# A change to a kernel

A Trainium2 kernel in Tile. Each change is traced through the code before it is run; then its result is given, and at the end why.

## The inputs

From the reference program:

~~~python
D_MODEL = 1024
BATCH = 1
SEQ = 256
DEPTH = 1
CTX_LEN = 256
GRID_W = 64
POOL_WINDOWS = (2, 4, 8, 16)
POOL_GROUPS = len(POOL_WINDOWS)
POOL_GROUP_DIM = 128
POOL_WIDTH = POOL_GROUPS * POOL_GROUP_DIM
GLA_HEADS = 4
GLA_DK = D_MODEL // 2
GLA_DV = D_MODEL
GLA_HK = GLA_DK // GLA_HEADS
GLA_HV = GLA_DV // GLA_HEADS
GLA_GATE_RANK = 16
GLA_GATE_NORMALIZER = 16.0
GLA_CHUNK = 64
N_BRANCHES = 2
IN_WIDTHS = (POOL_WIDTH, GLA_DK, GLA_DK, GLA_DV, GLA_DV, N_BRANCHES * D_MODEL, 2 * GLA_GATE_RANK)
IN_SPLITS = tuple(int(s) for s in np.cumsum(IN_WIDTHS)[:-1])
D_IN = int(sum(IN_WIDTHS))
N_GROUPS = 4
EXPERTS_PER_GROUP = 8
N_EXPERTS = N_GROUPS * EXPERTS_PER_GROUP
TOP_K_IN_GROUP = 2
D_EXPERT = D_MODEL // 2
MOD_CHUNKS = 6
EPS = 1e-6
DEPTH_2 = 2
CHUNK = 64
RMS_EPS = 1e-6
DN_WIDTH = D_MODEL // 2
DN_DHEAD = 128
DN_HEADS = DN_WIDTH // DN_DHEAD
DN_CONV = 4
SA_WIDTH = D_MODEL // 4
SA_DHEAD = 64
SA_HEADS = SA_WIDTH // SA_DHEAD
SA_DKV = SA_DHEAD
IDX_HEADS = 4
def setup_inputs(seed=0):
    out = dict(first_inputs(seed))
    for name, value in second_inputs(seed + 1).items():
        if name != "x":
            out[name + "_2"] = value
    return out
def setup_inputs(seed=0):
    import zlib
    import numpy as np
    out = dict(_drawn_inputs(seed))
    spreads = {}
    factors = {'router_grp_b': 8.0,
     'router_exp_b': 4.342,
     'hg_lb_2': 8.0,
     'hg_norm_2': 10.397,
     'gla_onorm_g': 2.914,
     'dn_norm_2': 5.892,
     'g_ffn_post_2': 3.044}
    for name, (base, spread) in spreads.items():
        noise = np.random.default_rng([zlib.crc32(name.encode()), seed]).standard_normal(out[name].shape)
        drawn = base * np.exp(spread * noise) if base else spread * noise
        out[name] = jnp.asarray(drawn.astype(out[name].dtype))
    for name, factor in factors.items():
        out[name] = (out[name] * factor).astype(out[name].dtype)
    return out
~~~

## The kernel

This version passes the check below. Parts that the changes do not touch are left out, as marked.

~~~python
import contextlib
import itertools
import numpy as _np
import concourse.bass as bass
import concourse.tile as tile
from concourse import mybir
F32 = mybir.dt.float32
F32R = mybir.dt.float32r
BF16 = mybir.dt.bfloat16
I32 = mybir.dt.int32
AF = mybir.ActivationFunctionType
OP = mybir.AluOpType
AX = mybir.AxisListType
P = 128
S = 256
D = 1024
KJ = D // P
# ... lines 18 to 22 left out
def _consts():
    i = _np.arange(P)
    a, b = i[:, None], i[None, :]
    same = (a // 64) == (b // 64)
    c = {}
    c["ident"] = (a == b)
    c["tri"] = same & (a <= b)
    c["ones"] = _np.ones((P, P))
# ... lines 31 to 33 left out
    for w, name in zip((2, 4, 8, 16), ("band0", "band1", "band2", "band3")):
        t = _np.arange(64)
        lo, hi = _np.clip(t - w // 2, 0, 64), _np.clip(t + w // 2, 0, 64)
        s = _np.arange(64)[:, None]
        m = ((s >= lo[None]) & (s < hi[None])) / (hi - lo)[None].astype(_np.float32) - _np.eye(64)
# ... lines 39 to 53 left out
class K:
# ... lines 55 to 60 left out
    def c(self, name):
        k = _CI[name]
        t, k = ((self.cst, k) if k < N_CONST1 else (self.cstb, k - N_CONST1) if k < N_CONST2
                else (self.cst2, k - N_CONST2))
        return t[:, k * P:(k + 1) * P]
    def wtile(self):
        return self.wst.tile([P, 2048], F32, name="w", tag="w")
    def slot(self, tag):
# ... lines 69 to 72 left out
        return self.wtile() if tag == "w" else self.t8("w8", tag) if tag in self.n8 else self.mw(tag)
    def load(self, dst, src):
        return self.nc.sync.dma_start(dst, src)
# ... lines 76 to 79 left out
    def bk(self, user="dense"):
        return self.bank(next(self.rings[user]))
# ... lines 82 to 85 left out
    def level(self, k, order=None):
        tc = self.tc
        kept = tc.cur_priority
        tc.cur_priority = self.levels.get(k, self.base + 40000 * (order or self.now).index(k))
# ... lines 90 to 92 left out
    def rsq(self, v, scale=1.0, tag=""):
        V, pool = self.nc.vector, self.sml
        n = v.shape[-1]
        k2 = -_np.sign(scale) * (abs(scale) / 2) ** (1 / 3)
# ... lines 97 to 99 left out
        V.tensor_scalar(t.bitcast(I32), v.bitcast(I32), 1, None, op0=OP.logical_shift_right)
# ... lines 101 to 117 left out
    def sums(self, x, tag):
        ss = self.sml.tile([P, 2], F32, name="pss", tag=f"pss{tag}", bufs=2)
# ... lines 120 to 122 left out
        self.nc.vector.tensor_scalar(v, ss[:, 0:1], ss[:, 1:2], D * EPS, op0=OP.add, op1=OP.add)
        return v
    normed0, first = None, []
    def diag(self, r, first=None):
        dg = self.sml.tile([P, P], F32, name="dg", tag="dg", bufs=2)
        ins = self.nc.vector.tensor_scalar(dg, self.c("ident"), r, None, op0=OP.mult).ins
# ... lines 129 to 132 left out
    def split(self, hi, lo, src):
        self.nc.scalar.copy(hi, src)
        with self.tc.issue_after(self.normed0) if self.normed0 else contextlib.nullcontext():
            self.nc.vector.tensor_sub(lo, src, hi.bitcast(F32))
    def hl(self, shape):
        hi = self.spl.tile([P, 1024], F32R, name="whi", tag="whi")
        lo = self.spl.tile([P, 1024], F32R, name="wlo", tag="wlo")
        n = shape[0] * shape[1]
        return [t[:, :n].rearrange("p (j c) -> p j c", j=shape[0]) for t in (hi, lo)]
    def mm(self, out, l, r, start=True, stop=True):
        return self.nc.tensor.matmul(out, l, r, start=start, stop=stop, skip_group_check=True)
# ... lines 144 to 147 left out
    def dense(self, view, pieces, X, evac, tokens=False, blocks=((0, P), (P, P)), apart=False, slot="w"):
        width = sum(n for _, n in pieces)
# ... lines 150 to 152 left out
        for c0, n in pieces:
            self.load(w[:, :, o:o + n], view[:, :, c0:c0 + n])
            o += n
        if not isinstance(X, list):
            X = [X]
        accs = [self.bk() for _ in X]
        def mms(a, xh, xl, hi, lo, j0):
            for n in range(2):
                for j in range(4):
                    k = j0 + j
                    first, last = k == 0 and n == 0, k == kj - 1
                    if tokens:
                        ts = slice(n * P, (n + 1) * P)
                        self.mm3(a[:, n * S:n * S + width], xh[:, k, ts], xl[:, k, ts], hi[:, j, :], lo[:, j, :],
                                 first, last)
                    else:
                        s0, m = blocks[n]
                        self.mm3(a[:m, n * S:(n + 1) * S], hi[:, j, s0:s0 + m], lo[:, j, s0:s0 + m],
                                 xh[:, k, :], xl[:, k, :], first, last)
        parts = []
        for j0 in range(0, kj, 4):
            hi, lo = self.hl((4, width))
            self.split(hi, lo, w[:, j0:j0 + 4, :])
            if apart:
                parts.append((hi, lo, j0))
            else:
                for a, (xh, xl) in zip(accs, X):
                    mms(a, xh, xl, hi, lo, j0)
# ... lines 181 to 185 left out
    def build(self):
        tc, nc = self.tc, self.nc
        with (tc.tile_pool(name="const", bufs=1) as self.cp,
# ... lines 189 to 191 left out
              tc.tile_pool(name="ps", bufs=1, space=bass.MemoryType.PSUM) as self.psA):
            self.cst = self.cp.tile([P, N_CONST1 * P], F32, name="cst")
            self.x = self.cp.tile([P, 2, D], F32, name="x")
# ... lines 195 to 198 left out
            else:
                self.load(self.cst, self.i["consts"][:, :N_CONST1 * P])
                self.load(self.x, self.i["x"][0].rearrange("(t p) d -> p t d", t=2))
                self.ring(pre=(0, 1, 2, 3))
                with tc.tile_pool(name="v2t", bufs=1) as tp:
# ... lines 204 to 208 left out
            else:
# ... lines 210 to 213 left out
                self.load(self.out[0].rearrange("(t p) d -> p t d", t=2), self.x)
    n8 = dict(C=2, X=2, V=2, K=1, S=1)
    order1 = ("g3 h0 ga v3 start pb v2 h1 u1 v0 g0 v1 u0 m lr1 q1 k0 g2 g1 lr0 k1 h2 h3 la end q0").split()
    x_at, apart1 = 1, True
    emit1 = ("m m lr0 m lr1 q1 m v0 v1 k0 m q0 la g0 m m g1 h0 k1 v2 h1 m v3 m m m m u0 g3 m ga0 ga1 m g2 ga2 ga3 "
             "u1 h2 pb2 m h3 pb1 pb3 ga4 ga5 ga6 pb0 m ga7").split()
# ... lines 220 to 223 left out
    def block1(self):
        tc = self.tc
        with (tc.tile_pool(name="p8", bufs=1) as self.p8,
              tc.tile_pool(name="b1c", bufs=1) as self.b1p):
            self.ring(dense=(0, 1, 2), h0=(3, 4), h1=(5, 6), la=(3, 4, 5, 6), mod=(7,), out=(3, 4, 5, 6), pre=(0, 1, 2))
            with tc.tile_pool(name="g1", bufs=1) as self.gp:
# ... lines 230 to 235 left out
    def mod_tile(self, ci, j, ps, w, sm_):
        wv = self.i["w_mod"][0].rearrange("(p j) c -> p j c", j=KJ)
        self.load(w, wv[:, j, ci * 2048:(ci + 1) * 2048])
        for g in range(4):
            self.mm(ps[32 * g:32 * g + 32, :], sm_[:, j, :], w[:, g * 512:(g + 1) * 512], j == 0, j == KJ - 1)
    def mod_cols(self, msb):
        ps = self.bk("pre")
        out = ps[:, :32].rearrange("p (j n w) -> p j n w", n=2, w=2)
        cols = self.c("ident").rearrange("k (n h r) -> k h n r", n=2, h=2)
        for j in range(KJ):
            for h in range(2):
                self.mm(out[64 * h:64 * h + 64, j], msb.rearrange("k (q j) -> k j q", j=KJ)[:, j, :], cols[:, h, :, 0:2])
        return out
    def mod_row(self, msb, g0, dst, scale):
        V = self.nc.vector
        hi, lo = (a[:, 0, :] for a in self.hl((1, 512)))
        self.split(hi, lo, msb)
        for h in range(2):
            r = 32 * (g0 + h)
            ps = self.bk("pre")
            l = self.idr[:, r:r + 1].to_broadcast([P, P])
            self.mm(ps, l, hi, True, False)
            self.mm(ps, l, lo, False, True)
            d = dst[:, h * 512:(h + 1) * 512]
            V.tensor_tensor(d, ps, d, op=OP.add)
            if scale != 1.0:
                V.tensor_scalar(d, d, scale, None, op0=OP.mult)
    def mixer1(self):
        nc, i, gp, bp = self.nc, self.i, self.gp, self.b1p
        V = nc.vector
        T = lambda name, shape, dt=F32, tag=None, bufs=1: gp.tile([P, *shape], dt, name=name, tag=tag or name, bufs=bufs)
        h3 = lambda t: t.rearrange("p (j t) -> p j t", t=S)
        L = lambda k: self.level(k, self.order1)
        with L("start"):
            cT, n1g, mb = T("cT", (2, KJ)), T("n1g", (KJ,)), T("mb", (2, KJ))
            ld = nc.scalar.dma_start
            ld(cT[:, 0, :], i["c"][0].rearrange("(p j) -> p j", j=KJ))
            ld(cT[:, 1, :], i["c_ctx"].rearrange("(p j) -> p j", j=KJ))
            ctx = self.t8("ctx", "S").rearrange("p (t d) -> p t d", t=2)
            self.load(ctx, i["ctx"][0].rearrange("(t p) d -> p t d", t=2))
            ld(self.cst, i["consts"][:, :N_CONST1 * P])
            rows = gp.tile([16, P], F32, name="rows")
            V.memset(rows, 0.0)
            l3 = lambda n, dt=F32: T(n, (512,), dt, tag="la", bufs=8)[:, :384].rearrange("p (j c) -> p j c", j=KJ)
            wl = l3("wl")
            V.memset(wl, 0.0)
            sm_, sg_ = T("sm_", (KJ, 32)), T("sg_", (2, KJ))
            V.memset(sm_, 0.0)
            wv = i["w_in"][0].rearrange("(p j) c -> p j c", j=KJ)
            self.table = nc.scalar.preload_act_table_set("natural_log_exp_and_others").ins
            with self.tc.issue_after(self.table):
                nc.scalar.activation(sg_, cT, AF.Exp, scale=-1.0)
            ld = nc.gpsimd.dma_start
            ld(n1g, i["norm1_g"][0].rearrange("(p j) -> p j", j=KJ))
            ld(mb, i["b_mod"][0, :2 * D].rearrange("(w p j) -> p w j", p=P, j=KJ))
            for d in range(2):
                ld(wl[:, :, 32 * d:32 * d + 16], wv[:, :, 5632 + 16 * d:5648 + 16 * d])
            ld(rows[0:4, :], i["gla_ab_f"][0].rearrange("(r c) -> r c", c=P))
            ld(rows[4:8, :], i["gla_ab_b"][0].rearrange("(r c) -> r c", c=P))
            ld(rows[8:12, :], i["pool_scale"][0].rearrange("(r c) -> r c", c=P))
            a2 = gp.tile([48, 512], F32, name="a2")
# ... lines 297 to 300 left out
            V.tensor_tensor(sm_[:, :, 0:2].rearrange("p j w -> p w j"), cT, sg_, op=OP.mult)
            psm = self.bk("mod")
            for j in range(KJ):
                self.mod_tile(0, j, psm, self.slot("XXCCKwwX"[j]), sm_)
                if j == self.x_at:
                    self.load(self.x, i["x"][0].rearrange("(t p) d -> p t d", t=2))
# ... lines 307 to 311 left out
            for x in (ctx, self.x):
                o = h3(self.t8("nT", "V"))
                for t in range(2):
                    dg = self.diag(self.rsq(self.sums(x[:, t, :], ""), D ** 0.5))
                    for j0 in (0, 4):
                        ps = self.bk("pre")
                        for j in range(4):
                            self.mm(ps[:, j * P:(j + 1) * P],
                                    x[:, t, :].rearrange("p (f j) -> p j f", j=KJ)[:, j0 + j, :], dg)
                        nc.scalar.copy(o[:, j0:j0 + 4, t * P:(t + 1) * P], ps.rearrange("p (j t) -> p j t", j=4))
                nT.append(o)
            msb = T("msb", (512,))
            late = nc.scalar.copy(msb, psm).ins
            later = []
            gq = lambda *a: later.append(a)
            onc = T("onc", (KJ,))
            for q in range(4):
                gq(onc[32 * q:32 * q + 32, :], i["gla_onorm_g"][0].rearrange("(p j) -> p j", j=KJ))
            self.cstb = bp.tile([P, (N_CONST2 - N_CONST1) * P], F32, name="cstb")
            gq(self.cstb, i["consts"][:, N_CONST1 * P:N_CONST2 * P])
            mc = self.mod_cols(msb)
# ... lines 333 to 335 left out
            wj = lambda n: mc[:, :, n, :].rearrange("p j w -> p w j")
            bc = lambda a: a[:, None, :].to_broadcast([P, 2, KJ])
# ... lines 338 to 341 left out
            for w, n, tag in ((1, nT[0], "C"), (0, nT[1], "X")):
                hi, lo = (h3(self.t8(m, tag, F32R)) for m in ("ah", "al"))
                for j in range(0, KJ, 2):
                    for q, eng in ((j, nc.scalar), (j + 1, V)):
                        a, b = A[:, w, q:q + 1], B[:, w, q:q + 1]
                        if eng is V:
                            V.tensor_scalar(n[:, q, :], n[:, q, :], a, b, op0=OP.mult, op1=OP.add)
                        else:
                            eng.activation(n[:, q, :], n[:, q, :], AF.Identity, scale=a, bias=b)
                    self.split(hi[:, j:j + 2, :], lo[:, j:j + 2, :], n[:, j:j + 2, :])
                CX.append((hi, lo))
            self.idr = T("idr", (P,), F32R)
            col = T("col", (16,))
            with self.tc.issue_after(late):
                nc.scalar.copy(self.idr, self.c("ident"))
                ps = self.bk("pre")
                nc.tensor.transpose(ps[:, :16], rows, self.c("ident")[:16, :16])
                V.tensor_copy(col, ps[:, :16])
        C, X = CX
        kall = self.t8("kall", "K").rearrange("p (h w t) -> p h w t", h=4, w=2)
        qT = T("qT", (4, S))
        vc, vx = (self.t8(n, "V").rearrange("p (t c) -> p t c", t=2) for n in ("vc", "vx"))
        sg = self.t8("sg", "S").rearrange("p (t c) -> p t c", t=2)
        lrT = gp.tile([48, 512], F32, name="lrT")
        G = dict(lrT=lrT, a2=a2, col=col, kall=kall, qT=qT, vc=vc, vx=vx, sg=sg, T=T, la={})
        wlh, wll = (l3(n, F32R) for n in ("wlh", "wll"))
        psl = self.bk()
        def lr(w):
            if w == 0:
                with self.tc.issue_after(late):
                    self.split(wlh, wll, wl)
            ah, al = CX[w]
            ts = slice(w * S, (w + 1) * S)
# ... lines 375 to 377 left out
        def k(n):
            def ev(*a):
                for w in range(2):
                    nc.scalar.copy(kall[:, 2 * n:2 * n + 2, w, :], a[w])
# ... lines 382 to 384 left out
        def v(n):
            def ev(*a):
                V.tensor_copy(vc[:, :, n * S:(n + 1) * S], a[0])
                nc.scalar.copy(vx[:, :, n * S:(n + 1) * S], a[1])
            self.dense(wv, [(1536 + 256 * n, 256)], [C, X], ev, tokens=True)
        def th(out, a, x):
            t = T("th", (2, S), bufs=2)
            with self.tc.issue_after(self.last_ln):
                nc.scalar.activation(t, a, AF.Tanh, scale=0.5)
# ... lines 394 to 400 left out
        def ga(n):
            if n % 4 == 0:
                gates.append(h3(self.t8("gate", "C")))
# ... lines 404 to 408 left out
        def u(n):
            uN, pT = T("uN", (2, S)), T("pT", (2, S))
# ... lines 411 to 415 left out
            nc.scalar.copy(pT, h3(ps))
            ps = self.bk()
            for b in range(2):
                self.mm(ps[:, b * S:(b + 1) * S], pw[:, 2 * n + b, :], pT[:, b, :])
# ... lines 420 to 429 left out
        g1b = bp.tile([P, D], F32, name="g1b")
        self.g2b = bp.tile([P, D], F32, name="g2b")
        AB2 = bp.tile([P, 2, KJ], F32, name="AB2")
        self.A2, self.B2 = AB2[:, 0, :], AB2[:, 1, :]
        n2g = T("n2g", (KJ,))
        gq(n2g, i["norm2_g"][0].rearrange("(p j) -> p j", j=KJ))
        for d, c0 in ((g1b, 2 * D), (self.g2b, 5 * D)):
            gq(d, i["b_mod"][0:1, c0:c0 + D].to_broadcast([P, D]))
        for n, c0 in ((1, 3 * D), (0, 4 * D)):
            gq(AB2[:, n, :], i["b_mod"][0, c0:c0 + D].rearrange("(p j) -> p j", j=KJ))
        self.rw, self.rb = bp.tile([P, KJ, 36], F32, name="rw"), bp.tile([P, 36], F32, name="rb")
        gq(self.rw[:, :, :4], i["router_grp_w"][0].rearrange("(p j) c -> p j c", j=KJ))
        gq(self.rw[:, :, 4:], i["router_exp_w"][0].rearrange("(p j) c -> p j c", j=KJ))
        gq(self.rb[:, :4], i["router_grp_b"].to_broadcast([P, 4]))
        gq(self.rb[:, 4:], i["router_exp_b"].to_broadcast([P, N_EXP]))
        mods = itertools.count()
        md = {}
        def cols(dst, mc, n):
            V.tensor_tensor(dst, mc[:, :, n, 0], dst, op=OP.add)
        def m():
            n = next(mods)
            ci, j = 1 + n // KJ, n % KJ
            if j == 0:
                md["ps"] = self.bk("mod")
            self.mod_tile(ci, j, md["ps"], self.wtile(), sm_)
            if j == KJ - 1:
                s = T("msb", (512,))
                nc.scalar.copy(s, md["ps"])
                if ci == 1:
                    self.mod_row(s, 0, g1b, 1.0)
                    cols(self.B2, self.mod_cols(s), 1)
                else:
                    self.mod_row(s, 2, self.g2b, 1.0)
                    cols(self.A2, self.mod_cols(s), 0)
                    V.scalar_tensor_tensor(self.A2, self.A2, 1.0, n2g, op0=OP.add, op1=OP.mult)
        steps = dict(k=k, q=q, v=v, g=g, ga=ga, u=u, pb=pb, lr=lr, m=m, h=lambda h: self.gla_head(h, G),
                     la=lambda: [self.gla_decay(h, d, G) for h in range(4) for d in range(2)])
        for e in self.emit1:
            name, n = e.rstrip("0123456789"), e[len(e.rstrip("0123456789")):]
            with L(e if e in self.order1 else name):
                steps[name](*([int(n)] if n else []))
                if e == "k0":
                    for a in later:
                        self.load(*a)
        with L("end"):
            self.router()
        with L("end"):
            oh, ol = (h3(self.t8(n, "V", F32R)) for n in ("oh", "ol"))
            for j0 in range(0, KJ, 2):
                ps = self.bk("out")
                for j in range(2):
                    for t in range(2):
                        nc.tensor.transpose(ps[:, j * S + t * P:j * S + (t + 1) * P],
                                            sg[:, t, :].rearrange("p (f j) -> p j f", j=KJ)[:, j0 + j, :], self.c("ident"))
# ... lines 484 to 488 left out
        self.gates, self.g1b = gates, g1b
        return oh, ol
    def mixer1_out(self, oh, ol):
        nc, i = self.nc, self.i
        V = nc.vector
        h3 = lambda t: t.rearrange("p (j t) -> p j t", t=S)
        gates = self.gates
        with self.level("end", self.order1):
            mh, ml = (h3(self.t8(n, "X", F32R)) for n in ("mh", "ml"))
            gv_ = i["w_gla_br"][0].rearrange("(p j) c -> p j c", j=KJ)
            for n in range(4):
                s = slice(2 * n, 2 * n + 2)
# ... lines 501 to 511 left out
            def mm(t, k, hi, lo):
                ts = slice(t * P, (t + 1) * P)
                for n in range(2):
                    cs = slice(n * 512, (n + 1) * 512)
                    self.last_mm = self.mm3(ys[t][n], mh[:, k, ts], ml[:, k, ts], hi[:, 0, cs], lo[:, 0, cs], k == 0, k == KJ - 1).ins
            late = []
            for q in range(0, KJ, 2):
                w = self.slot(self.slots_o[q // 2]).rearrange("p (j c) -> p j c", j=2)
                self.last_load = self.load(w, wv[:, q:q + 2, :]).ins
                if q in self.fetch_o and "moe" in self.stages:
                    self.wfetch(1)
                for j in range(2):
                    k = q + j
                    hi, lo = (a[:, j:j + 1, :] for a in (self.xh, self.xl)) if q == 2 else self.hl((1, D))
                    self.split(hi, lo, w[:, j:j + 1, :])
                    mm(0, k, hi, lo)
                    if q in (0, 4):
                        mm(1, k, hi, lo)
                    else:
                        late.append((1, k, hi, lo))
            for t in range(2):
# ... lines 533 to 535 left out
                for n in range(2):
                    cs = slice(n * 512, (n + 1) * 512)
                    V.tensor_tensor(ys[t][n], ys[t][n], self.g1b[:, cs], op=OP.mult)
                    self.x_done = V.tensor_tensor(self.x[:, t, cs], self.x[:, t, cs], ys[t][n], op=OP.add).ins
    def gla_decay(self, h, d, G):
        nc, T = self.nc, G["T"]
        V = nc.vector
        ps = self.bk("la")
# ... lines 544 to 546 left out
        nc.scalar.activation(tmp, ps, AF.Abs, bias=b)
        V.tensor_scalar(la, ps, b, 0.0, op0=OP.add, op1=OP.min)
        with self.tc.issue_after(self.table):
            nc.scalar.activation(tmp, tmp, AF.Exp, scale=-1.0)
        self.last_ln = nc.scalar.activation(tmp, tmp, AF.Ln, bias=1.0).ins
        V.tensor_tensor(la, la, tmp, op=OP.subtract)
        G["la"][h, d] = la
    def gla_head(self, h, G):
        nc, T = self.nc, G["T"]
        V = nc.vector
        bk = lambda: self.bk(f"h{h % 2}")
        c3 = lambda t: t.rearrange("p (n t) -> p n t", t=64)
        kh, qh, vc, vx, sg = G["kall"][:, h], G["qT"][:, h, :], G["vc"], G["vx"], G["sg"]
        hs = slice(h * S, (h + 1) * S)
        qd, ki, st = [], [], [{}, {}]
        for d in range(2):
            la = G["la"][h, d]
            p = la if d == 0 else T("scan", (512,), tag="scan", bufs=2)
            rem = T("rem", (512,), tag="rem", bufs=2)
            V.tensor_tensor_scan(p, self.m1, la, 0.0, op0=OP.mult, op1=OP.add)
            last = c3(p[:, S:])[:, :, 63:64]
            dec = T("dec", (4,), bufs=4)
            nc.scalar.activation(dec[:, :, None], last, AF.Exp, scale=1.0 / 16)
            lb = last.to_broadcast([P, 4, 64])
# ... lines 571 to 579 left out
            nc.scalar.activation(rem, rem, AF.Exp, scale=1.0 / 16)
            V.tensor_tensor(rem, rem, kh.rearrange("p w t -> p (w t)"), op=OP.mult)
            nc.scalar.activation(qe, cum, AF.Exp, scale=1.0 / 16)
            V.tensor_tensor(qe, qe, qh, op=OP.mult)
            nc.scalar.activation(ke, cum, AF.Exp, scale=-1.0 / 16)
            V.tensor_tensor(ke, ke, kh[:, 1, :], op=OP.mult)
            qd.append(qe)
            ki.append(ke)
            ps = bk()
            for t in range(4):
                nc.tensor.transpose(ps[:, t * P:(t + 1) * P], rem[:, t * P:(t + 1) * P], self.c("ident"))
            kr = T("krN", (512,), bufs=3)
            nc.scalar.copy(kr, ps)
            ps = bk()
            for t in range(2):
                self.mm(ps[:, :S], kr[:, t * P:(t + 1) * P], vc[:, t, hs], t == 0, t == 1)
            s = T("st", (S,), bufs=10)
            nc.scalar.copy(s, ps[:, :S])
            order = (0, 1, 2, 3) if d == 0 else (3, 2, 1, 0)
            for n in order:
                st[d][n] = s
                if n == order[-1]:
                    break
                ps = bk()
                r = slice(64 * (n % 2), 64 * (n % 2) + 64)
                self.mm(ps[:, :S], kr[r, (2 + n // 2) * P:(3 + n // 2) * P], vx[r, n // 2, hs])
                s2 = T("st", (S,), bufs=10)
                V.scalar_tensor_tensor(s2, s, dec[:, n:n + 1], ps[:, :S], op0=OP.mult, op1=OP.add)
                s = s2
        sc = []
        for d in range(2):
            ps = bk()
            for t in range(2):
                ts = slice(t * P, (t + 1) * P)
                self.mm(ps[:, ts], ki[d][:, ts], qd[d][:, ts])
            s = T("sc", (S,), bufs=2)
            nc.gpsimd.memset(s, 0.0)
            w = lambda a: a.rearrange("p (t c) -> p t c", t=2)
            V.copy_predicated(w(s), self.c(("tri", "trit")[d]).bitcast(I32)[:, None, :].to_broadcast([P, 2, P]),
                              w(ps[:, :S]))
            sc.append(s)
        V.tensor_tensor(sc[0], sc[0], sc[1], op=OP.add)
        ps = bk()
        for t in range(2):
            o = ps[:, t * S:(t + 1) * S]
            self.mm(o, sc[0][:, t * P:(t + 1) * P], vx[:, t, hs], True, False)
            for n in (2 * t, 2 * t + 1):
                r = slice(64 * (n % 2), 64 * (n % 2) + 64)
                for d in range(2):
                    self.mm(o[r, :], qd[d][:, n * 64:(n + 1) * 64], st[d][n], False, d == 1)
        ss = T("oss", (2,), bufs=2)
        for t in range(2):
            self.square(ps[:, t * S:(t + 1) * S], ss[:, t:t + 1])
        V.tensor_scalar(ss, ss, S * EPS, None, op0=OP.add)
        y = self.rsq(ss, 0.5 * S ** 0.5, "o")
        for t in range(2):
            V.scalar_tensor_tensor(sg[:, t, hs], ps[:, t * S:(t + 1) * S], y[:, t:t + 1], sg[:, t, hs],
                                   op0=OP.mult, op1=OP.mult)
# ... lines 638 to 642 left out
    def moe_setup(self):
        nc, i, mx = self.nc, self.i, self.mx
        V = nc.vector
# ... lines 646 to 648 left out
        order = [(k, q) for q in range(n + 1) for k in ("w1", "w3", "w2")]
        order = [(k, q - (k == "w2")) for k, q in order if 0 <= q - (k == "w2") < n]
        for k, e0 in ((k, 2 * q) for k, q in order):
            nj = 4 if k != "w2" else 2
            if k == "w2" and e0 == N_EXP - 2:
                for c in range(4):
                    self.wparts.append([wv[k][e0 + q, :, :, c * 256:(c + 1) * 256] for q in range(2)])
            else:
                for j0 in (0, nj):
                    for q in range(2):
                        self.wparts.append([wv[k][e0 + q, :, j0:j0 + nj, :]])
# ... lines 660 to 665 left out
        self.xh, self.xl = (mx.tile([P, 2, D], F32R, name=n) for n in ("xnh", "xnl"))
    def router(self):
        V = self.nc.vector
        ps = self.bk("pre")
        for j in range(KJ):
            self.mm(ps[:, :36], self.B2[:, j:j + 1].to_broadcast([P, P]), self.rw[:, j, :], j == 0, j == KJ - 1)
        V.tensor_tensor(self.rb, ps[:, :36], self.rb, op=OP.add)
        V.tensor_tensor(self.rw, self.rw, self.A2[:, :, None].to_broadcast([P, KJ, 36]), op=OP.mult)
    def wfetch(self, n=1, after=None):
        for _ in range(n):
            if self.wnext < len(self.wparts):
# ... lines 677 to 679 left out
                if src is None:
                    self.rows = w.rearrange("p (k c) -> p k c", k=2)
                    for k, r in enumerate((self.i["final_norm_g"][None, :], self.i["g_mix_pre_2"][0:1, :])):
                        self.load(self.rows[:, k, :], r.to_broadcast([P, D]))
                    self.nc.vector.tensor_tensor(self.rows[:, 1, :], self.rows[:, 0, :], self.rows[:, 1, :], op=OP.mult)
                    continue
                w = w.rearrange("p (q j c) -> p q j c", q=len(src), j=src[0].shape[1])
                with self.tc.issue_after(after) if after else contextlib.nullcontext():
                    for q, v in enumerate(src):
                        self.load(w[:, q], v)
                self.wready.append([w[:, 0, j] for j in range(w.shape[2])] if len(src) == 1 else w)
    def load_first(self):
        for w, (e, j) in self.firsts:
            self.load(w, self.wfirst[e][0][:, 2 * j:2 * j + 2, :])
    def moe(self):
        tc, nc, mx = self.tc, self.nc, self.mx
        self.phase()
        self.ring(pre=(0, 1, 2, 7), acc=(3, 4, 5, 6))
# ... lines 698 to 711 left out
    def route(self, xh, xl, cw, pos, ovw, cnt):
        tc, nc, mx = self.tc, self.nc, self.mx
        V = nc.vector
# ... lines 715 to 721 left out
        self.accs = [[self.bk("acc") for n in range(2)] for t in range(2)]
        rs, pl = [], []
        for t in range(2):
            x = self.x[:, t, :]
            xT = xTs[:, :, t * P:(t + 1) * P]
            rs.append(self.rsq(self.sums(x, "r"), D ** 0.5, "r"))
            for j0 in (0, 4):
                ps = self.bk("pre")
                with tc.issue_after(self.last_mm):
                    for j in range(4):
                        nc.tensor.transpose(ps[:, j * P:(j + 1) * P], x.rearrange("p (f j) -> p j f", j=KJ)[:, j0 + j, :],
                                            self.c("ident"))
                nc.scalar.copy(xT[:, j0:j0 + 4, :], ps.rearrange("p (j t) -> p j t", j=4))
            ps = self.bk("pre")
            pl.append(ps)
            for j in range(KJ):
                self.mm(ps[:, :36], xT[:, j, :], self.rw[:, j, :], j == 0, j == KJ - 1)
            with tc.issue_after(self.last_mm):
                for n in range(2):
                    self.mm(self.accs[t][n], self.c("ident"), x[:, n * 512:(n + 1) * 512], True, False)
        for t in range(2):
            r, ps = rs[t], pl[t]
            with tc.issue_after(self.x_done) if not t else contextlib.nullcontext():
# ... lines 745 to 755 left out
                V.tensor_tensor(em.rearrange("p (g e) -> p g e", g=4), lg[:, 8:].rearrange("p (g e) -> p g e", g=4),
                                mk[:, :, None].to_broadcast([P, 4, 8]), op=OP.add)
# ... lines 758 to 761 left out
                ps = self.bk("pre")
                if t:
                    self.mm(ps[:, :N_EXP], self.c("ones"), sel[:, 0, :], True, False)
                self.mm(ps[:, :N_EXP], self.c("sfull"), sel[:, t, :], t == 0, True)
                V.scalar_tensor_tensor(pos[:, t, :], ps[:, :N_EXP], 1.0, sel[:, t, :], op0=OP.add, op1=OP.mult)
                late.append((lg, gt, gm, em, top))
        ohs = [self.one_hot(0, t, pos) for t in range(2)]
        for t in range(2):
# ... lines 770 to 772 left out
            for j0 in (0, 4):
                js = slice(j0, j0 + 4)
# ... lines 775 to 780 left out
        V.tensor_reduce(oc, over, axis=AX.XY, op=OP.add)
        ps = self.bk("pre")
        self.mm(ps[:1, :1], oc, self.c("ones")[:, :1])
# ... lines 784 to 795 left out
        V.tensor_tensor(ovw, over, cw, op=OP.mult)
# ... lines 797 to 799 left out
    def one_hot(self, g, t, pos):
        o = self.mx.tile([P, S], F32R, name="oh", tag="oh", bufs=2)
        self.last_oh = self.nc.vector.tensor_tensor(
            o.rearrange("p (e s) -> p e s", e=4), self.iota1[:, None, :].to_broadcast([P, 4, CAP]),
            pos[:, t, 4 * g:4 * g + 4, None].to_broadcast([P, 4, CAP]), op=OP.is_equal).ins
# ... lines 805 to 809 left out
    def overflow(self, xh, xl, ovw, hT, oh):
        tc, nc, i = self.tc, self.nc, self.i
        V = nc.vector
        f4 = [w.rearrange("p j c -> p (j c)") for w, _ in self.firsts]
        tl = lambda name, w: self.mx.tile([P, w], F32, name=name)
        for j in range(KJ):
            ps = self.bk("pre")
            for t in range(2):
                for x in (xh, xl):
                    self.mm(ps[:, t * P:(t + 1) * P], x[:, t, j * P:(j + 1) * P].bitcast(F32),
                            self.c("ident"), x is xh, x is xl)
            V.tensor_scalar(hT[:, j, :], ps[:, :S], self.A2[:, j:j + 1], self.B2[:, j:j + 1], op0=OP.mult, op1=OP.add)
        cnt, col, m = tl("e", 1), tl("ocol", 2), tl("om", N_EXP)
        V.memset(cnt, 0.0)
        with tc.For_i(0, N_EXP, 1) as e:
# ... lines 825 to 828 left out
            for f in range(4):
                ps = self.bk("pre")
                for k, n in enumerate(("moe_w1", "moe_w3")):
                    v = i[n][0].rearrange("e (p j) c -> e p j c", j=KJ)
                    w = f4[1 + k].rearrange("p (j c) -> p j c", j=KJ)
                    self.load(w, v[bass.ds(e, 1), :, :, f * P:(f + 1) * P].rearrange("e p j c -> (e p) j c"))
# ... lines 835 to 839 left out
            for n in range(2):
                cs = slice(n * 512, (n + 1) * 512)
                pss = [self.bk("pre") for _ in range(2)]
                for f in range(0, 4, 2):
                    w = f4[1 + f // 2].rearrange("p (f c) -> p f c", f=2)
                    self.load(w, v[bass.ds(e, 1), :, f:f + 2, cs].rearrange("e p f c -> (e p) f c"))
                    for t in range(2):
                        for q in range(2):
                            self.mm(pss[t], hid[:, f + q, t * P:(t + 1) * P], w[:, q, :], f + q == 0, f + q == 3)
                for t in range(2):
                    o = f4[3][:, t * 512:(t + 1) * 512]
                    V.scalar_tensor_tensor(o, pss[t], col[:, t:t + 1], self.g2b[:, cs], op0=OP.mult, op1=OP.mult)
                    self.mm(self.accs[t][n], self.c("ident"), o, False, False)
# ... lines 853 to 858 left out
        pair, before = None, None
# ... lines 860 to 887 left out
    def weighted(self, k, t, oh, cw):
        o = self.mx.tile([P, P], F32, name="ohw", tag="ohw", bufs=2)
        two = lambda a: a.rearrange("p (e s) -> p e s", e=2)
        self.nc.vector.tensor_tensor(two(o), two(oh[:, (k % 2) * P:(k % 2 + 1) * P].bitcast(F32)),
                                     cw[:, t, 2 * k:2 * k + 2, None].to_broadcast([P, 2, CAP]), op=OP.mult)
        return o
    def gather(self, xh, xl, oh, xg=None):
        nc, V = self.nc, self.nc.vector
        A, B = self.A2, self.B2
        if xg is None:
            xg = self.mx.tile([P, KJ, S], F32, name="xg", tag="xg")
        pss = [self.bk("pre") for _ in range(KJ // 2)]
        for t in range(2):
            for j in range(KJ):
                for x in (xh, xl):
                    self.mm(pss[j // 2][:, j % 2 * S:(j % 2 + 1) * S], x[:, t, j * P:(j + 1) * P], oh[t],
                            t == 0 and j % 2 == 0 and x is xh, t == 1 and x is xl)
                if t and j % 2:
                    ps = pss[j // 2]
                    V.tensor_scalar(xg[:, j - 1, :], ps[:, :S], A[:, j - 1:j], B[:, j - 1:j], op0=OP.mult, op1=OP.add)
                    nc.scalar.activation(xg[:, j, :], ps[:, S:], AF.Identity, scale=A[:, j:j + 1], bias=B[:, j:j + 1])
        return xg
    def up(self, pr, xg, ohw):
        nc, V, mx = self.nc, self.nc.vector, self.mx
        h = []
        for _ in range(2):
# ... lines 914 to 927 left out
        V.tensor_tensor(hid, hid, h[1], op=OP.mult)
# ... lines 929 to 932 left out
        nc, V = self.nc, self.nc.vector
        ps = self.bk("pre")
# ... lines 935 to 938 left out
        ps = self.bk("pre")
        for t in range(2):
            nc.tensor.transpose(ps[:, t * P:(t + 1) * P], ohw[t], self.c("ident"))
# ... lines 942 to 955 left out
    def add(self, c, width, ps, sh, PT, pw, ohw, last=False):
        cs = slice(c * width, (c + 1) * width)
# ... lines 958 to 968 left out
    def down_last(self, *pair):
        sh = pair[0]
        hT = sh[:, 512:].rearrange("p (j s) -> p j s", j=4)
        pss = []
# ... lines 973 to 983 left out
    def gains(self, n):
        cs = slice(n * 512, (n + 1) * 512)
# ... lines 986 to 992 left out
    def finish(self):
# ... lines 994 to 1002 left out
        for t in range(2):
            for n in range(2):
                cs = slice(n * 512, (n + 1) * 512)
# ... lines 1006 to 1008 left out
        V = self.nc.vector
# ... lines 1010 to 1014 left out
    def scale_x(self):
        for t in range(2):
            r = self.rsq(self.s1[t][:, 0:1], D ** 0.5, "r")
            for n in range(2):
                cs = slice(n * 512, (n + 1) * 512)
                with self.tc.issue_after(self.normed0) if self.normed0 else contextlib.nullcontext():
                    self.nc.vector.tensor_scalar(self.x[:, t, cs], self.x[:, t, cs], r, None, op0=OP.mult)
    order = ("gates v1 z1 v0 chunks cq q1 hg q0 bq cf inv out z0 sp1 rest sp0 k0 ci qi k1 cg").split()
# ... lines 1023 to 1026 left out
    def vec2_load(self, tp):
        i, gq = self.i, self.nc.gpsimd.dma_start
        self.rows2 = []
        for l in range(2):
            rows = tp.tile([54, P], F32, name=f"rows2{l}")
# ... lines 1032 to 1044 left out
    def vec2(self):
        nc, i, vp = self.nc, self.i, self.v2p
        self.v2 = []
        for l in range(2):
            v = {}
            rows, fr, al0 = self.rows2[l]
            ps = self.bk("pre")
            nc.tensor.transpose(ps[:, :54], rows, self.c("ident")[:54, :54])
            for q in range(2):
                nc.tensor.transpose(ps[:, 64 + 66 * q:130 + 66 * q], fr[q], self.c("ident")[:66, :66])
# ... lines 1055 to 1066 left out
            if l == 0:
                e = vp.tile([P, 2, 2], F32, name="lbe")
                m = vp.tile([P, 2], F32, name="lbm")
                hl = col[:, 50:54].rearrange("p (l n) -> p l n", l=2)
# ... lines 1071 to 1086 left out
    def post_norm(self, t, ys, g):
        V = self.nc.vector
# ... lines 1089 to 1096 left out
        for n in range(2):
            cs = slice(n * 512, (n + 1) * 512)
            V.scalar_tensor_tensor(self.x[:, t, cs], pg[:, cs], r, self.x[:, t, cs], op0=OP.mult, op1=OP.add)
    def pre_norm(self, t, g, hu):
        xg = self.tmp("xg")
        for n in range(2):
            cs = slice(n * 512, (n + 1) * 512)
# ... lines 1104 to 1111 left out
                nc.tensor.transpose(ps[:, j * P:(j + 1) * P], xj[:, j0 + j, :], self.c("ident"))
# ... lines 1113 to 1116 left out
        nc, V = self.nc, self.nc.vector
        ts = slice(t * P, (t + 1) * P)
        ps = self.bk("pre")
# ... lines 1120 to 1162 left out
                with tc.tile_pool(name="pre", bufs=1) as pp:
# ... lines 1164 to 1214 left out
    def down(self, view, order, dh, dl, post, l, pre, ln, late_):
        order = list(order)
# ... lines 1217 to 1219 left out
        def mm(t, k, hi, lo):
            ts = slice(t * P, (t + 1) * P)
            for n in range(2):
                cs = slice(n * 512, (n + 1) * 512)
                self.mm3(ys[t][n], dh[:, k, ts], dl[:, k, ts], hi[:, 0, cs], lo[:, 0, cs],
                         k == order[0], k == order[-1])
        tail = []
        for q in range(0, len(order), 2):
            w = self.wtile().rearrange("p (j c) -> p j c", j=2)
            self.load(w, view[:, order[q]:order[q] + 2, :])
            for j in range(2):
                k = order[q + j]
                late = q + j >= len(order) - late_
                if late and q + j < len(order) - 2:
                    hi, lo = (a.bitcast(F32R)[:, None, :] for a in self.late())
                else:
                    hi, lo = self.hl((1, D))
# ... lines 1237 to 1256 left out
    def conv(self, out, ps, taps, raw=None):
# ... lines 1258 to 1267 left out
    def mixer(self, l, mp, hh, hl, hu, rb):
        nc, v = self.nc, self.v2[l]
        V = nc.vector
# ... lines 1271 to 1275 left out
        T = lambda name, shape, dt=F32, tag=None, bufs=1: mp.tile([P, *shape], dt, name=name, tag=tag or name, bufs=bufs)
        X = (hh, hl)
        other = "AB"[self.side == "A"]
        wv = self.i["w_in_2"][l].rearrange("(p j) c -> p j c", j=KJ)
        ident = self.c("ident")
# ... lines 1281 to 1315 left out
        def load(n, u):
            def ev(a):
                for b in range(2):
                    c = 2 * u + b
                    self.conv(qkv[n][:, c, :], a[:, b, :],
                              [v["conv"][:, k, 4 * n + c:4 * n + c + 1] for k in range(4)],
                              T("raw", (S,), bufs=2) if b else None)
                x = qkv[n][:, 2 * u:2 * u + 2, :]
                self.silu2(T, x, x)
            self.dense(wv, [(512 * n + 256 * u, 256)], X, ev)
        oh, ol = (self.big(n, other) for n in ("oh", "ol"))
        sz, sg = T("sz", (2, 512)), T("sg", (2, S))
        qi, bq, cq, ci = (T(n, (2, S)) for n in ("qi", "bq", "cq", "ci"))
# ... lines 1329 to 1332 left out
        steps = dict(
# ... lines 1334 to 1343 left out
            ci=lambda: self.dense(wv, [(3276, 256)], X, lambda a: nc.scalar.copy(ci, a), tokens=True),
# ... lines 1345 to 1363 left out
        nc, V = self.nc, self.nc.vector
# ... lines 1365 to 1373 left out
        V.scalar_tensor_tensor(ga, ga, 0.0, gb, op0=OP.max, op1=OP.add)
        V.scalar_tensor_tensor(ga, ga, -1.0, v["a"][:, None, :].to_broadcast([P, 2, 4]), op0=OP.mult, op1=OP.mult)
        nc.scalar.activation(bt, baN[:, :, :4], AF.Exp, scale=-1.0)
        V.tensor_scalar(bt, bt, 1.0, None, op0=OP.add)
        V.reciprocal(bt, bt)
        ps = self.bk("delta")
# ... lines 1380 to 1407 left out
        ps = self.bk("delta")
        for t in range(2):
            for h in range(4):
                nc.tensor.matmul(ps[:, 4 * t + h:4 * t + h + 1], sq[:, h, t * P:(t + 1) * P], self.c("ones")[:, :1],
                                 start=True, stop=True, skip_group_check=True)
        return ps[:, :8]
    def delta_inverse(self, T, kT, gt):
        nc, V = self.nc, self.nc.vector
        ident = self.c("ident")
        hv = lambda a: a.rearrange("p (h c) -> p h c", h=4)
        E = gt["E"]
        ps = self.sumsq(T, kT)
# ... lines 1420 to 1470 left out
    def delta_rest(self, T, qkv, gt, dn):
        nc, V = self.nc, self.nc.vector
        ident = self.c("ident")
# ... lines 1474 to 1502 left out
        ps = self.sumsq(T, qT)
# ... lines 1504 to 1520 left out
        dn.update(qd=qT, kd=kd, qk=qk, u0=u0, wk=wk, gl=gt["gl"], rq=rq)
    def delta_chunks(self, T, v, dn, sz, oh, ol):
        nc = self.nc
        V = nc.vector
        hv = lambda a: a.rearrange("p (h c) -> p h c", h=4)
        qd, kd, qk, u0, wk, gl, rq = (dn[k] for k in ("qd", "kd", "qk", "u0", "wk", "gl", "rq"))
# ... lines 1527 to 1564 left out
        nc, V = self.nc, self.nc.vector
# ... lines 1566 to 1574 left out
        ps = self.bk("delta")
        for h in range(4):
            nc.tensor.transpose(ps[:, h * P:(h + 1) * P], o_[:, t, h, :], self.c("ident"))
# ... lines 1578 to 1582 left out
    def sparse(self, t, T, bq, kk2, vN, qi, ki2, wi, oh, ol):
        nc = self.nc
        V = nc.vector
# ... lines 1586 to 1605 left out
        for _ in range(8):
# ... lines 1607 to 1611 left out
        mx, sm_ = T("mx", (4, 1), bufs=2), T("smx", (4, 1), bufs=2)
        V.tensor_reduce(mx, rl, axis=AX.X, op=OP.max, negate=True)
# ... lines 1614 to 1622 left out
                nc.tensor.transpose(ps[:, h * P:(h + 1) * P], rl[:, h, kt * P:(kt + 1) * P], self.c("ident"))
# ... lines 1624 to 1635 left out
        nc, V = self.nc, self.nc.vector
# ... lines 1637 to 1641 left out
        nc.scalar.activation(cf, cf, AF.Exp, scale=-1.0)
# ... lines 1643 to 1646 left out
        V.tensor_tensor_scan(fl(B), self.m1, fl(cf), 0.0, op0=OP.mult, op1=OP.add)
        return kk, B
    def hgrn(self, T, v, hg, cq, sg, ci, oh, ol):
        nc = self.nc
        V = nc.vector
# ... lines 1652 to 1691 left out
        V.tensor_tensor(ck(ke), last.to_broadcast([P, 2, 4, 64]), ck(B), op=OP.subtract)
# ... lines 1693 to 1695 left out
        V.tensor_tensor(qs, qs, cq, op=OP.mult)
# ... lines 1697 to 1711 left out
        for h in range(4):
            r = slice(64 * (h % 2), 64 * (h % 2) + 64)
            hs = slice(64 * h, 64 * h + 64)
# ... lines 1715 to 1722 left out
        ps = self.bk("hgrn")
# ... lines 1724 to 1731 left out
        ps = self.bk("hgrn")
# ... lines 1733 to 1760 left out
~~~

## The check

Each version is built for the chip and then run in the instruction-level simulator with its race detector on. The run must end, and the outputs must be finite and agree with the reference within bounds. A version can fail by a data race, a semaphore race, a deadlock, NaN or inf, wrong values, a read of memory that it has not written, or a refusal by the build. The simulator fills memory that was never written with NaN and refuses most reads of bytes that still belong to an earlier tile. Tile gives a tile its slot at its first write; tiles of one tag take their slots in the order in which the code first writes them, while other ready work may be reordered; a deadlock over slots is found when the kernel is built. The race detector takes semaphore waits and drains, with what follows from them, as order. Queue order serves between TensorE's matmuls and transposes, except in the row-tile case below; on another engine it does not order a compute instruction's write after an earlier compute instruction's read, whatever the distance. It also counts as data races, when nothing orders them, two engines on one PSUM bank and 32-partition quadrant, reads included; two matmuls from different row tiles of one tiling mode into one bank and quadrant; and two Pool instructions in which different Q7 cores both read or both write the same 16 partitions, the cores being counted from each operand's start partition. A wait on an engine's compute instruction covers its earlier compute instructions. Most reads of SBUF or PSUM bytes last written under another tensor's name are refused, padding included.

## Change 1, to the kernel above

~~~diff
--- before.py
+++ after.py
@@ -558,7 +558,7 @@
         c3 = lambda t: t.rearrange("p (n t) -> p n t", t=64)
         kh, qh, vc, vx, sg = G["kall"][:, h], G["qT"][:, h, :], G["vc"], G["vx"], G["sg"]
         hs = slice(h * S, (h + 1) * S)
-        qd, ki, st = [], [], [{}, {}]
+        qd, ki, krs, decs, st = [], [], [], [], [{}, {}]
         for d in range(2):
             la = G["la"][h, d]
             p = la if d == 0 else T("scan", (512,), tag="scan", bufs=2)
@@ -590,22 +590,33 @@
                 nc.tensor.transpose(ps[:, t * P:(t + 1) * P], rem[:, t * P:(t + 1) * P], self.c("ident"))
             kr = T("krN", (512,), bufs=3)
             nc.scalar.copy(kr, ps)
-            ps = bk()
+            krs.append(kr)
+            decs.append(dec)
+        pss, s = [bk() for _ in range(2)], [None, None]
+        def chunk(k, at):
+            for d in range(2):
+                n = 3 * d + k * (1 - 2 * d)
+                r = slice(64 * (n % 2), 64 * (n % 2) + 64)
+                self.mm(pss[d][:, at:at + S], krs[d][r, (2 + n // 2) * P:(3 + n // 2) * P], vx[r, n // 2, hs])
+        def step(k, at):
+            for d in range(2):
+                n = 3 * d + k * (1 - 2 * d)
+                s2 = T("st", (S,), bufs=10)
+                V.scalar_tensor_tensor(s2, s[d], decs[d][:, n:n + 1], pss[d][:, at:at + S], op0=OP.mult, op1=OP.add)
+                s[d] = st[d][n + 1 - 2 * d] = s2
+        for d in range(2):
             for t in range(2):
-                self.mm(ps[:, :S], kr[:, t * P:(t + 1) * P], vc[:, t, hs], t == 0, t == 1)
-            s = T("st", (S,), bufs=10)
-            nc.scalar.copy(s, ps[:, :S])
-            order = (0, 1, 2, 3) if d == 0 else (3, 2, 1, 0)
-            for n in order:
-                st[d][n] = s
-                if n == order[-1]:
-                    break
-                ps = bk()
-                r = slice(64 * (n % 2), 64 * (n % 2) + 64)
-                self.mm(ps[:, :S], kr[r, (2 + n // 2) * P:(3 + n // 2) * P], vx[r, n // 2, hs])
-                s2 = T("st", (S,), bufs=10)
-                V.scalar_tensor_tensor(s2, s, dec[:, n:n + 1], ps[:, :S], op0=OP.mult, op1=OP.add)
-                s = s2
+                self.mm(pss[d][:, :S], krs[d][:, t * P:(t + 1) * P], vc[:, t, hs], t == 0, t == 1)
+        chunk(0, S)
+        for d in range(2):
+            s[d] = st[d][3 * d] = T("st", (S,), bufs=10)
+            nc.scalar.copy(s[d], pss[d][:, :S])
+        step(0, S)
+        pss = [bk() for _ in range(2)]
+        for k in (1, 2):
+            chunk(k, (k - 1) * S)
+        for k in (1, 2):
+            step(k, (k - 1) * S)
         sc = []
         for d in range(2):
             ps = bk()
@@ -623,9 +634,9 @@
         for t in range(2):
             o = ps[:, t * S:(t + 1) * S]
             self.mm(o, sc[0][:, t * P:(t + 1) * P], vx[:, t, hs], True, False)
-            for n in (2 * t, 2 * t + 1):
-                r = slice(64 * (n % 2), 64 * (n % 2) + 64)
-                for d in range(2):
+            for d in range(2):
+                for n in (2 * t, 2 * t + 1):
+                    r = slice(64 * (n % 2), 64 * (n % 2) + 64)
                     self.mm(o[r, :], qd[d][:, n * 64:(n + 1) * 64], st[d][n], False, d == 1)
         ss = T("oss", (2,), bufs=2)
         for t in range(2):
~~~

### Trace

1. The diff, in order.
 - Hunk 1 adds the lists `krs` and `decs` in `gla_head`.
 - Hunk 2 keeps the `krN` and `dec` tiles of both directions and moves the state recurrence out of the `d` loop. `chunk` writes half a bank of `pss[d]` and `step` reads it into an `st` tile. The two-matmul opening state goes to columns 0:256 and chunk 0 to columns 256:512 of the first pair of banks. Chunks 1 and 2 go to the two halves of a second pair. Tags touched are `krN` (3), `dec` (4) and `st` (10); PSUM ring `h0` is (3,4) and `h1` is (5,6).
 - Hunk 3 swaps the `n` and `d` loops of the output accumulation.

2. Indices of the recurrence. For d=0, `n = 3 * d + k * (1 - 2 * d)` gives 0, 1, 2 for k=0, 1, 2. For d=1 it gives 3, 2, 1. The removed `order` used the same chunks, 3 being skipped forwards and 0 backwards. `st[d][n + 1 - 2 * d]` stores forward states 1, 2, 3 and backward states 2, 1, 0. The opening state goes to `st[d][3 * d]`, so to 0 and 3. All eight entries exist before the output loop reads `st[d][n]`, and `decs[d][:, n:n + 1]` is the column the removed code used. The arithmetic agrees.

3. Does a closure see the right banks? `chunk` and `step` look up `pss` in the enclosing function when called. `chunk(0, S)` and `step(0, S)` meet the first pair; `pss = [bk() for _ in range(2)]` rebinds it before `chunk(1, 0)`. `s` is a list and is altered in place. Nothing stale is read.

4. Slots.
 - One head writes two `krN` tiles. Three slots let the next head write one; its second waits for the older head's first `kr`, last read by `chunk(2, S)` with d=0, which needs no tile of the newer head.
 - `dec` has two tiles per head in four slots.
 - `st` has eight tiles per head in ten slots, the same number as the removed code. Each new `st` tile is first written by the instruction after its `T("st", ...)` call, and the order of first writes is opening d0, opening d1, then the steps. The ninth and tenth belong to the next head; its third waits for the present head's output matmuls, which do not need the next head.
 No cycle appears.

5. Bank supply for head 0. The ring yields two banks, 3 and 4. The first `pss` takes both, whose transposed contents have been copied out by `nc.scalar.copy(kr, ps)`. The second `pss` takes both again after `step(0, S)` has read the first pair. The `sc` banks follow after `step(2, S)`. At most two are held, so nothing waits for a third.

6. Size and bits. `pss[d][:, at:at + S]` with `at=256` covers fp32 columns 256:512, inside the 512 of a bank. The opening group is t=0 with start, t=1 with stop, both directions finishing before `chunk(0, S)`. The latter's `start=True` clears the whole bank's written-bits but not its data, as the Trainium skill states in "PSUM — Partial Sum Buffer". No later matmul adds to the opening columns. `chunk(2, S)` likewise clears bits over the data of `chunk(1, 0)`, which was a complete single matmul. Values survive.

7. Readers of the first pair. ACT runs `nc.scalar.copy(s[d], pss[d][:, :S])` and DVE runs `step(0, S)` on the same bank. Could they overlap? `step` takes `s[d]` as input, and that is the copy's output, so DVE waits for the copy. TensorE's `chunk(0, S)` comes before the copy in the code and touches the same bank, so ACT's read waits for it. This closes.

8. Row tiles in the first pair. The opening matmuls contract over 128 partitions, `krs[d][:, ...]` against `vc[:, t, hs]`. `chunk(0, S)` contracts over 64: rows 0:64 for d=0 (n=0) and rows 64:128 for d=1 (n=3). The check counts two row tiles of one tiling mode; a 128-row matmul and a 64-row one are of different modes. Each first bank gets only one 64-row matmul, so that pair does not meet the clause.

9. Row tiles in the second pair, by hand for head 0, assigning the pair as banks a and b.
 - `chunk(1, 0)`, d=0: n=1, `r = 64:128`, bank a, columns 0:256.
 - `chunk(1, 0)`, d=1: n=2, `r = 0:64`, bank b, columns 0:256.
 - `chunk(2, S)`, d=0: n=2, `r = 0:64`, bank a, columns 256:512.
 - `chunk(2, S)`, d=1: n=1, `r = 64:128`, bank b, columns 256:512.
 The stationary operand is 64 rows by 128 columns, so each output covers partitions 0:128, all four quadrants. In bank a the row tile at 64 is followed by the row tile at 0, both in the 64-row mode; in bank b the reverse. Does the disjointness of the columns help? The clause speaks of bank and quadrant, and the Trainium skill in the same PSUM page says different row tiles may not access one bank at the same time and that software must keep them apart.

10. Is there a wait between the two writes of bank a? `chunk(2, S)` for d=0 reads `krs[0]`, written by the ACT copy before `chunk(0, S)`, and `vx`, written by the `v` steps long before. Neither depends on `chunk(1, 0)`. The bank's previous contents were released by `step(0, S)`, which also precedes `chunk(1, 0)`. The only DVE readers of the second pair are `step(1, 0)` and `step(2, S)`, issued after all four matmuls by the separate loop `for k in (1, 2): step(...)`. No wait that covers `chunk(1, 0)` is required for `chunk(2, S)`. What remains is TensorE queue order, and that serves except across row tiles. The removed code had a fresh `bk()` for each chunk: in a two-bank ring a bank came round only after DVE had read its previous chunk, and that read carried the wait.

11. Could other scheduled work supply the wait by chance? A TensorE instruction from elsewhere would have to sit between the two and wait on something that itself follows `chunk(1, 0)`. The `step` of that bank cannot come first, because it follows `chunk(2, S)` on the same bank in the code. The same pattern occurs for four heads and two banks each, so all eight places would have to be covered by accident.

12. Hunk 3. Every `qd[d][:, n*64:(n+1)*64]` matmul contracts over 128 partitions and varies only the output rows 0:64 or 64:128, which are column tiles. All add to columns opened by the `sc[0]` matmul with `start=True`. Reordering `d` and `n` alters only the rounding order; both directions still add once to each half.

13. Weighing. Indices, slots, bits and capacity hold, and the finite values should be right. The fault is step 9: 64-row matmuls from row tiles 0 and 64 enter one bank and the same quadrants with no wait between. It follows from the code order on essentially every schedule and is first met in head 0's `chunk(2, S)`. The forecast is a data race reported by the detector.

Verdict before the run: it fails with a data race (chance of passing: 4 in 100).

### Result

The version failed with a data race.

~~~text
PsumBankConflict: PSUM bank conflict (core 0): PE WRITE(bk3_1192) and the earlier PE WRITE(bk3_1192) both use PSUM bank 4, partitions 0-31, and nothing orders them: the earlier instruction is PE instruction #571 and engine PE is only synchronized with PE instructions through #563. PSUM collision: two Tensor Engine matmuls from different row tiles (stationary operands at SBUF partitions 64 and 0, tiling mode 64x128) write the same PSUM bank quadrant (partitions 0-127 and 0-127) without ordering. The PE array runs different row tiles of one tiling mode concurrently; on trn2 this is NRT error 1004 (PSUM_COLLISION) at 4 or more fp32 columns per matmul and silently wrong sums at 1-2 columns.
Prior Instruction I-1194 :  PE Matmult wait:S[DVE_49]>=114 out=[dt.float32@bk3_1192_set:[[512, 128], [1, 256]]] in=[dt.float32@vx_362_set+131072:[[2048, 64], [1, 256]], dt.float32@krN_1152_set+33024:[[512, 64], [1, 128]]] start_tensor_calc=True stop_tensor_calc=True tile_size=(64, 128) tile_position=(64, 0) 
Current Instruction I-1196 :  PE Matmult out=[dt.float32@bk3_1192_set+256:[[512, 128], [1, 256]]] in=[dt.float32@vx_362_set+1024:[[2048, 64], [1, 256]], dt.float32@krN_1152_set+384:[[512, 64], [1, 128]]] start_tensor_calc=True stop_tensor_calc=True tile_size=(64, 128) tile_position=(0, 0)  update:S[PE_49]+=10
~~~

## Trying a fix

Step 9 found it: I-1194 is `chunk(1, 0)`, d=0, at tile position (64, 0); I-1196 is `chunk(2, S)`, d=0, at (0, 0), in `bk3_1192` 256 columns on. Crossing `pss` for k=2 in `chunk` and `step` gives each bank one row tile.

~~~diff
--- before.py
+++ after.py
@@ -598,10 +598,10 @@
                 n = 3 * d + k * (1 - 2 * d)
                 r = slice(64 * (n % 2), 64 * (n % 2) + 64)
-                self.mm(pss[d][:, at:at + S], krs[d][r, (2 + n // 2) * P:(3 + n // 2) * P], vx[r, n // 2, hs])
+                self.mm(pss[d ^ (k // 2)][:, at:at + S], krs[d][r, (2 + n // 2) * P:(3 + n // 2) * P], vx[r, n // 2, hs])
         def step(k, at):
             for d in range(2):
                 n = 3 * d + k * (1 - 2 * d)
                 s2 = T("st", (S,), bufs=10)
-                V.scalar_tensor_tensor(s2, s[d], decs[d][:, n:n + 1], pss[d][:, at:at + S], op0=OP.mult, op1=OP.add)
+                V.scalar_tensor_tensor(s2, s[d], decs[d][:, n:n + 1], pss[d ^ (k // 2)][:, at:at + S], op0=OP.mult, op1=OP.add)
                 s[d] = st[d][n + 1 - 2 * d] = s2
         for d in range(2):
~~~

Bank a then takes chunk n=1 of both directions, rows 64:128, and bank b chunk n=2, rows 0:64, so TensorE queue order serves. The columns stay disjoint, and reuse of the first pair still waits for `step(0, S)`. The new risk is that each direction's last step depends on the other bank; all four matmuls precede those steps in the code and need none of them, so no cycle arises. Slot counts are unchanged. A pass is expected. Chance of passing: 92 in 100.

The patched version passed the check.

The patched version passed, so keeping one row tile per bank in the second pair is enough for the check, and the values agree within bounds; it was not run on a chip. The patch cures the fault without needing a wait between the two matmuls of a bank. It gives up nothing of the packing: both chunks still precede both steps, but a bank now serves both directions. The printed code shows no other place to mend.

## Why change 1 failed

The rule comes from the check and is backed by the Trainium skill's "PSUM — Partial Sum Buffer": two matmuls from different row tiles of one tiling mode may not write one bank and quadrant unordered. Before the change, each chunk had its own `ps = bk()` and was followed by its `V.scalar_tensor_tensor`; a bank of the two-bank ring came round only after that read.

The fault is real on a chip: the same page reports error 1004, measured for such writes at 4 or more fp32 columns, and each write here has 256.

The trace in hindsight. Steps 9 and 10 decided it and hold. The first run settles the doubt of step 11 for the reported pair; that all eight places race is not shown, since that run stopped at its first report. Step 5's "3 and 4" comes from the printed `h0=(3, 4)`; the message places the tile named `bk3_1192` in PSUM bank 4, and the lines that map ring numbers to banks are left out. The build found no deadlock over slots in either version, which agrees with step 4. The patched version's pass bears out the value findings of steps 2, 3 and 6 and the reordering of step 12, together and not each alone. Step 12 is wrong that hunk 3 alters the rounding order: in either loop order each half of the rows gets its `d = 0` matmul and then its `d = 1` matmul, so the order of additions to each element stays the same.

To carry over. When matmuls on partition slices of less than 128 rows are packed into one PSUM bank, list each one's row tile per bank and quadrant. Give each bank and quadrant one row tile, or require a wait between different ones of one tiling mode, even where the columns are disjoint, and check whether a removed per-matmul bank rotation with its read had supplied that wait.
